# A change to a kernel

A Trainium2 kernel in raw Bass for eight cores. Each change is traced through the code before it is run; then its result is given, and at the end why.

## The inputs

From the reference program:

~~~python
D_MODEL = 1024
BATCH = 8
SEQ = 2048
DEPTH = 2
DEC_BATCH = 128
DEC_SEQ = 8
PAST_LEN = 16384
N_META = 16
D_CONV = D_MODEL
CONV_W = 31
D_POOL = D_MODEL
POOL_WINDOWS = (2, 4, 8, 16)
N_POOL_GROUPS = len(POOL_WINDOWS)
POOL_GC = D_POOL // N_POOL_GROUPS
POOL_MAX = max(POOL_WINDOWS)
D_FF = ((8 * D_MODEL // 3 + 127) // 128) * 128
FFN_CONV_W = 3
D_IN = 2 * D_CONV + D_POOL + 2 * D_MODEL
EPS = 1e-6
def setup_inputs(seed: int = 0) -> dict:
    key = jax.random.key(seed)
    ks = jax.random.split(key, 24)
    f32 = jnp.float32
    nrm = lambda k, shape, s: (jax.random.normal(k, shape, f32) * s)
    return {
        "x_prompt": nrm(ks[0], (BATCH, SEQ, D_MODEL), 1.0),
        "x_sample": nrm(ks[1], (DEC_BATCH, DEC_SEQ, D_MODEL), 1.0),
        "state_conv": nrm(ks[2], (DEPTH, DEC_BATCH, CONV_W - 1, D_CONV), 0.5),
        "state_pool": nrm(ks[3], (DEPTH, DEC_BATCH, POOL_MAX - 1, D_POOL), 1.0),
        "state_ffn": nrm(ks[4], (DEPTH, DEC_BATCH, FFN_CONV_W - 1, 2 * D_FF), 1.0),
        "meta_tokens": nrm(ks[5], (N_META, D_MODEL), 1.0),
        "norm1_g": 1.0 + nrm(ks[6], (DEPTH, D_MODEL), 0.02),
        "w_in": nrm(ks[7], (DEPTH, D_MODEL, D_IN), D_MODEL ** -0.5),
        "conv_dw": nrm(ks[8], (DEPTH, CONV_W, D_CONV), CONV_W ** -0.5),
        "conv_b": nrm(ks[9], (DEPTH, D_CONV), 0.02),
        "ln_g": 1.0 + nrm(ks[10], (DEPTH, D_CONV), 0.02),
        "ln_b": nrm(ks[11], (DEPTH, D_CONV), 0.02),
        "w_conv_out": nrm(ks[12], (DEPTH, D_CONV, D_MODEL), D_CONV ** -0.5),
        "w_pool": nrm(ks[13], (DEPTH, N_POOL_GROUPS, POOL_GC, POOL_GC), POOL_GC ** -0.5),
        "pool_scale": 1.0 + nrm(ks[14], (DEPTH, D_POOL), 0.02),
        "w_out": nrm(ks[15], (DEPTH, D_MODEL, D_MODEL), D_MODEL ** -0.5),
        "norm2_g": 1.0 + nrm(ks[16], (DEPTH, D_MODEL), 0.02),
        "w_up": nrm(ks[17], (DEPTH, D_MODEL, 2 * D_FF), D_MODEL ** -0.5),
        "ffn_dw": nrm(ks[18], (DEPTH, FFN_CONV_W, 2 * D_FF), FFN_CONV_W ** -0.5),
        "w_down": nrm(ks[19], (DEPTH, D_FF, D_MODEL), D_FF ** -0.5),
        "final_g": 1.0 + nrm(ks[20], (D_MODEL,), 0.02),
    }
~~~

## The kernel

This version passes the check below. Parts that the changes do not touch are left out, as marked.

~~~python
import numpy as np
from contextlib import ExitStack
import concourse.bass as bass
import concourse.mybir as mybir
from concourse.bass_utils import run_bass_kernel_spmd
F32 = mybir.dt.float32
BF16 = mybir.dt.bfloat16
AF = mybir.ActivationFunctionType
ALU = mybir.AluOpType
D = 1024
NCH = 8
SEQ = 2048
NMETA = 16
NSEQ = 16
DSEQ = 8
NS = NSEQ * DSEQ
NTOK = NMETA + SEQ + NS
DEPTH = 2
DFF = 2816
NF = 22
CW = 31
CJ = 8
PWIN = (2, 4, 8, 16)
EPS = 1e-6
NSLOT = 6
NRING = 6
TW = 510
MAXT = 1172
V_N1G, V_CB, V_LNG, V_LNB, V_PS, V_N2G, V_FG = 0, 2, 4, 6, 8, 10, 12
NVEC = 13
class Seg:
    def __init__(self, kind, lo, n, pc):
        self.kind, self.lo, self.n, self.pc = kind, lo, n, pc
class Tile:
    def __init__(self, idx, lo, n, segs):
        self.idx, self.lo, self.n, self.segs = idx, lo, n, segs
class Group:
    def __init__(self, idx, p0, pw, has_s):
        self.idx, self.p0, self.pw, self.has_s = idx, p0, pw, has_s
        self.first, self.last = idx == 0, has_s
        self.tg = pw + (NS if has_s else 0)
        self.tiles = [Tile(i, TW * i, TW, [Seg("P", TW * i, TW, 0)]) for i in range(pw // TW)]
        lo = TW * (pw // TW)
        segs = [Seg("P", lo, pw - lo, 0)] if lo < pw else []
        if has_s:
            segs.append(Seg("S", 0, NS, pw - lo))
        if segs:
            self.tiles.append(Tile(len(self.tiles), lo, pw - lo + (NS if has_s else 0), segs))
        self.nt = len(self.tiles)
        self.end = self.nt - 1
GROUPS = [Group(0, 0, 1020, False), Group(1, 1020, 1044, True)]
NPW = 3
NWIN = NPW + NSEQ
class Sig:
    def __init__(self, handle, name, old, step=1):
        self.sem, self.name, self.step = handle, name, step
        self.at = old.at if old else {}
        self.known, self.count = bool(old), 0
    def hit(self, key):
        self.count += self.step
        self.at[key] = self.count
        return self.sem
class Engine:
    def __init__(self, eng):
        self.e, self.seen = eng, {}
    def wait_ge(self, sig, key):
        v = sig.at[key] if sig.known else sig.at.get(key, 0)
        if v > self.seen.get(sig.name, 0):
            self.e.wait_ge(sig.sem, v)
            self.seen[sig.name] = v
SIGS = ("const zsq za zg cv zp wp gb wco ga wo ls uv ug dn "
        "sq sd sga cs zx sgb sgc lsq lm2 lln lsd av ag gl "
        "rs hn fha fsa sha glu fhz fsz shz lvar lna lu lu2 cso et ps pb pm gat xo mask dcv vt1 vt gt1 gt hw hh am xd yf gam").split()
class P:
    def __init__(self, old=None):
        self.nc = nc = bass.Bass("TRN2", target_bir_lowering=False)
        self.es = es = ExitStack()
        self.old = old
        di = lambda name, shape: nc.dram_tensor(name, shape, F32, kind="ExternalInput").ap()
        do = lambda name, shape: nc.dram_tensor(name, shape, F32, kind="ExternalOutput").ap()
        a = self.ap = {}
        a["tokens"] = di("tokens", [128, NCH * NTOK])
        a["old_conv"] = di("old_conv", [DEPTH, NSEQ, 22, D])
        a["old_pool"] = di("old_pool", [DEPTH, NSEQ, 7, D])
        a["state_conv"] = di("state_conv", [DEPTH, 128, NCH * NSEQ * 30])
        a["state_pool"] = di("state_pool", [DEPTH, 128, NCH * NSEQ * 15])
        a["state_ffn"] = di("state_ffn", [DEPTH, 128, 2 * NF * 2 * NSEQ])
        a["vectors"] = di("vectors", [128, NCH * NVEC])
# ... lines 89 to 105 left out
        sb = lambda name, shape, dt=BF16: es.enter_context(nc.sbuf_tensor(name, shape, dt))
        self.bank = [es.enter_context(nc.psum_tensor(f"bank{i}", [128, 512], F32)) for i in range(8)]
# ... lines 108 to 114 left out
        self.mask = sb("mask", [128, 32])
# ... lines 116 to 122 left out
        self.hw = sb("hw", [128, NCH, 10 * NWIN])
        self.hh = [sb(f"hh{l}", [128, NCH, 2]) for l in range(DEPTH)]
        self.sq = [sb(f"sq{i}", [128, 512]) for i in range(3)]
        self.f = [sb(f"f{i}", [128, 512], F32) for i in range(2)]
        self.wsum = [sb(f"wsum{i}", [128, 528], F32) for i in range(2)]
        self.lu = [self.f[1]] + self.wsum
        self.awid = awid = 30 + 1044 + NSEQ * 38
        with ExitStack() as one:
            self.cs = one.enter_context(nc.sbuf_tensor("cs", [128, NCH, MAXT], BF16))
            self.pm = one.enter_context(nc.sbuf_tensor("pm", [128, NCH, MAXT], BF16))
            self.sconv = one.enter_context(nc.sbuf_tensor("sconv", [128, NCH, NSEQ * 30], BF16))
            self.spool = one.enter_context(nc.sbuf_tensor("spool", [128, NCH, NSEQ * 15], BF16))
        self.act = sb("act", [128, NF, MAXT])
        with ExitStack() as two:
            sbt = lambda name, shape, dt=BF16: two.enter_context(nc.sbuf_tensor(name, shape, dt))
            self.acc = [sbt(f"acc{i}", [128, 512], F32) for i in range(4)]
            self.gl = [sbt(f"gl{i}", [128, 512], F32) for i in range(3)]
            self.accg = [sbt(f"accg{i}", [128, 512], F32) for i in range(4)]
        with ExitStack() as ahead:
            self.xa = ahead.enter_context(nc.sbuf_tensor("xahead", [128, NCH, TW], F32))
        with ExitStack() as zero:
            self.ident = zero.enter_context(nc.sbuf_tensor("ident", [128, 128], F32))
        self.zext = [sb(f"zext{i}", [128, 15 + 1044 + NSEQ * 23]) for i in range(2)]
        self.shift = [sb("shift0", [128, 4, awid])]
        self.sg = [sb(f"sg{i}", [128, 512], F32) for i in range(3)]
        with ExitStack() as five:
            self.shift.append(five.enter_context(nc.sbuf_tensor("shift1", [128, 4, awid], BF16)))
        self.lnA = sb("lnA", [128, MAXT], F32)
        self.lnB = sb("lnB", [128, MAXT], F32)
        self.lnrest = sb("lnrest", [128, 4 * awid - 4 * MAXT])
        with ExitStack() as six:
            self.tailF = [six.enter_context(nc.sbuf_tensor(f"tailF{i}", [128, 2 * NF, n], F32)) for i, n in enumerate((2, 2 * NSEQ))]
        self.tailA = [sb(f"tailA{i}", [128, NCH, n], F32) for i, n in enumerate((30, NS))]
        self.tailP = [[sb(f"tailP{i}{j}", [128, n], F32) for j in range(2)] for i, n in enumerate((15, NS))]
        self.et = sb("et", [128, 16], F32)
        self.aful = [sb(f"aext{i}", [128, 3 + awid]) for i in range(2)]
        self.dcv = [sb(f"dcv{i}", [128, CJ * 4, 32]) for i in range(2)]
        self.aext = [b[:, 3:] for b in self.aful]
        was = old.s if old else {}
        self.s = {n: Sig(es.enter_context(nc.semaphore(f"s_{n}")), n, was.get(n)) for n in SIGS}
        dma = lambda n: Sig(es.enter_context(nc.semaphore(n)), n, was.get(n), 16)
        for n in [f"wload{i}" for i in range(NSLOT)] + [f"xpart{t}{k}" for t in range(2) for k in range(4)] + ["pin", "rin0", "rin1", "rina", "xin0", "xin1", "xin2", "yout0", "yout1", "yout2", "yold0", "yold1", "xnew0", "xnew1", "cin0", "cin1", "fin0", "fin1", "pout0", "pout1", "xain", "stin", "sfin", "mout", "fout", "scopy"]:
            self.s[n] = dma(n)
        self.wload = [self.s[f"wload{i}"] for i in range(NSLOT)]
        self.rin = [self.s["rin0"], self.s["rin1"]]
# ... lines 168 to 172 left out
        self.fin = [self.s["fin0"], self.s["fin1"]]
# ... lines 174 to 182 left out
    for G in GROUPS:
# ... lines 184 to 206 left out
def xcols(G, t):
    lo = NCH * (G.p0 + t.lo)
    return slice(lo, lo + NCH * t.n)
def sview(t, G, H):
    w = H + DSEQ
    return t[:, H + G.pw:H + G.pw + NSEQ * w].rearrange("p (s w) -> p s w", w=w)
def ext(t, G, H, seg, back):
    if seg.kind == "P":
        lo = H + seg.lo - back
        return t[:, lo:lo + seg.n]
    return sview(t, G, H)[:, :, H - back:H - back + DSEQ]
def cols(b, seg):
    v = b[:, seg.pc:seg.pc + seg.n]
    return v if seg.kind == "P" else v.rearrange("p (s t) -> p s t", t=DSEQ)
def tails(G, t, H):
    out = []
    for seg in t.segs if G.last else []:
        if seg.kind == "P":
            lo = max(seg.lo, G.pw - H)
            if seg.lo + seg.n > lo:
                out.append((0, seg.pc + lo - seg.lo, seg.lo + seg.n - lo, lo - (G.pw - H)))
        else:
            out.append((1, seg.pc, seg.n, 0))
    return out
def wins(b, w, lo, hi):
    return b.rearrange("p (n k) -> p n k", k=w)[:, :, lo:hi]
def up_cols(b, t, back):
    return b[:, 2 - back:2 - back + t.n] if len(t.segs) == 1 else wins(b[:, 0:10 * NWIN], 10, 2 - back, 10 - back)
def tile_cols(b, t):
    return b[:, 0:t.n] if len(t.segs) == 1 else wins(b[:, 0:t.n], 8, 0, 8)
def mix_units(G):
    return [(2 * q + cc, t) for q in (3, 2, 1, 0) for t in G.tiles for cc in range(2)]
def merge_units(G):
    n = 6 if G.nt == 2 else 4
    return [(d, t) for t in G.tiles for d in range(n)] + [(d, t) for d in range(n, NCH) for t in G.tiles]
def by_tile(G):
    return [(d, t) for t in G.tiles for d in range(NCH)]
def up_units(G):
    return [(f, t) for t in G.tiles for f in (0, 1)] + [(f, t) for f in range(2, NF) for t in G.tiles]
def down_units(G, l):
    n = 4 if G.last and l + 1 == DEPTH else 6
    return [(d, t) for d in range(n) for t in G.tiles] + [(d, t) for t in G.tiles for d in range(n, NCH)]
LN_PLAN = {2: ((0, 8, 5, 6, 1), (7, 2, 12, 14, 1)),
           3: ((0, 8, 5, 6, 1), (7, 1, 16, 17, 1), (18, 2, 23, 25, 2))}
def ab_hook(G, t):
    return LN_PLAN[G.nt][t.idx][2]
def square_hook(G, t, c):
    return LN_PLAN[G.nt][t.idx][0] + c // LN_PLAN[G.nt][t.idx][1]
def applied(G, h):
    done = 0
    for t in G.tiles:
        first, rate = LN_PLAN[G.nt][t.idx][3:]
        n = rate * max(0, h - first + 1)
        if G.nt == 2 and h >= NCH * G.nt:
            n += h - NCH * G.nt + 1
        done += min(NCH, n)
    return done
def ahead_unit(t):
    return (4, 9, 12)[t.idx]
def store_chunk(k):
    return 2 + k
def load_unit(t, k):
    return 1 + 3 * (4 * t.idx + k)
def sq_slot(K, key):
    return K.bk.get(("sq", key), 0)
def pe_program(K):
    nc, pe, S, bk = K.nc, K.pe, K.s, K.bk
    freed = {}
    ring = [0]
    def take(name, b=None):
        if b is None:
            b = ring[0] % NRING
            ring[0] += 1
        bk[name] = b
        if b in freed:
            pe.wait_ge(*freed[b])
        return b
    def norm_sum(kind, G, l, c, t):
        i = (kind, G.idx, l, t.idx, c)
        if kind == "n1" and l == 0 and G.idx > 0:
            b = bk[("ahead", t.idx)] = take(i) if c == 0 else bk[("ahead", t.idx)]
        else:
            b = 6 + t.idx % 2
            if c == 0 and b in freed:
                pe.wait_ge(*freed[b])
        pe.wait_ge(S["sq"], i)
        nc.tensor.matmul(K.bank[b][:, 0:t.n], lhsT=K.onesD[:, :], rhs=K.sq[sq_slot(K, i)][:, 0:t.n],
                         start=(c == 0), stop=(c == NCH - 1)).then_inc(S["zsq"].hit(i), 1)
        freed[b] = (S["sd"], (kind, G.idx, l, t.idx))
    def weight(*tag):
        i = K.wi[tag]
        pe.wait_ge(K.wload[i % NSLOT], i)
        return K.wslot[i % NSLOT]
    def dense(b, w, cc, src, t, sig, key, nkc=8):
        for kc in range(nkc):
            ins = nc.tensor.matmul(K.bank[b][:, 0:t.n], lhsT=w[:, kc, 128 * cc:128 * (cc + 1)], rhs=src[:, kc, t.lo:t.lo + t.n],
                                   start=(kc == 0), stop=(kc == nkc - 1))
        ins.then_inc(S[sig].hit(key), 1)
    pe.wait_ge(S["const"], "all")
    pend = []
    for G in GROUPS:
        g, t0 = G.idx, G.tiles[0]
        for l in range(DEPTH):
# ... lines 310 to 313 left out
            for t in G.tiles:
                four = [(take((nm, g, l, c, t.idx), 6 + (nm == "zg") if (t.idx, c) == (1, 0) else None), nm, w, c)
                        for c in (0, 1) for nm, w in (("za", wa), ("zg", wg))]
                for kc in range(8):
                    pe.wait_ge(S["hn"], ("n1", g, l, t.idx, kc))
                    for b, nm, w, c in four:
                        ins = nc.tensor.matmul(K.bank[b][:, 0:t.n], lhsT=w[:, kc, 128 * c:128 * (c + 1)], rhs=K.h[:, kc, t.lo:t.lo + t.n],
# ... lines 321 to 338 left out
                        norm_sum("n1", G, l, c, G.tiles[1])
            def conv(c):
                r, w = K.shift[c % 2], K.dcv[c % 2]
                pe.wait_ge(S["dcv"], (g, l, c))
                for t in G.tiles:
                    i = (g, l, c, t.idx)
                    b = take(("cv",) + i)
                    pe.wait_ge(K.rin[c % 2], (g, l, c))
                    if c == 0:
                        pe.wait_ge(S["rina"], (g, l))
                    for seg in t.segs:
                        for j in range(CJ):
# ... lines 351 to 355 left out
            def ln_sum(c, t):
                i = (g, l, t.idx, c)
                if c == 0:
                    pe.wait_ge(*freed[6])
                    pe.wait_ge(*freed[7])
                pe.wait_ge(S["cs"], (g, l, c, t.idx))
                nc.tensor.matmul(K.bank[6][:, 0:t.n], lhsT=K.onesD[:, :], rhs=K.cs[:, c, t.lo:t.lo + t.n],
                                 start=(c == 0), stop=(c == NCH - 1))
                pe.wait_ge(S["lsq"], i)
                nc.tensor.matmul(K.bank[7][:, 0:t.n], lhsT=K.onesD[:, :], rhs=K.sq[sq_slot(K, ("ln",) + i)][:, 0:t.n],
                                 start=(c == 0), stop=(c == NCH - 1)).then_inc(S["ls"].hit(i), 1)
                freed[6] = freed[7] = (S["lvar"], (g, l, t.idx))
            for c in range(2, NCH):
# ... lines 369 to 388 left out
            for u, (d, t) in enumerate(mix_units(G)):
# ... lines 390 to 395 left out
                for c2 in range(2):
                    pe.wait_ge(S["pb"], (g, l, d - d % 2 + c2, t.idx))
                dense(b, wp, d % 2, K.pm[:, d - d % 2:d - d % 2 + 2, :], t, "wp", i, nkc=2)
                freed[b] = (S["pm"], i)
# ... lines 400 to 409 left out
            for u, (d, t) in enumerate(merge_units(G), len(mix_units(G))):
# ... lines 411 to 415 left out
                b = take(("wco",) + i)
                pe.wait_ge(S["cso"], (g, l, t.idx, NCH - 1))
                dense(b, wc, d % 2, K.cs, t, "wco", i)
                freed[b] = (S["gam"], i)
                for t2 in G.tiles[1:]:
                    for c in range(NCH):
                        if u == square_hook(G, t2, c) + 1:
                            ln_sum(c, t2)
            for d, t in by_tile(G):
                i = (g, l, d, t.idx)
                wo = weight("wo", g, l, d // 2)
                b = take(("wo",) + i)
                pe.wait_ge(S["gat"], (g, l, NCH - 1, t.idx))
                dense(b, wo, d % 2, K.pm, t, "wo", i)
                freed[b] = (S["xo"], i)
                while len(pend) > (0 if t.idx < 2 else 3):
                    norm_sum(*pend.pop(0))
                pend.append(("n2", G, l, d, t))
            def past_rows(b, fc):
                pe.wait_ge(S["sfin"], l)
                return nc.tensor.matmul(wins(K.bank[b][:, 10 * NPW:10 * NWIN], 10, 0, 2), lhsT=K.identb[:, :],
                                        rhs=wins(K.sffn[:, fc, :], 2, 0, 2), start=False, stop=True)
            def up(b, w, cc, kc, t):
                one = len(t.segs) == 1
                rhs = K.hx[:, kc, t.lo:t.lo + 2 + t.n] if one else K.hw[:, kc, :]
                return nc.tensor.matmul(K.bank[b][:, 0:2 + t.n if one else 10 * NWIN], lhsT=w[:, kc, 128 * cc:128 * (cc + 1)], rhs=rhs,
                                        start=(kc == 0), stop=(kc == 7 and one))
            wv, wg = weight("uv", g, l, 0), weight("ug", g, l, 0)
            for t in G.tiles:
                four = [(take((nm, g, l, f, t.idx), 6 + (nm == "ug") if (t.idx, f) == (1, 1) else None), nm, w, f)
                        for f in (0, 1) for nm, w in (("uv", wv), ("ug", wg))]
                if len(t.segs) > 1:
                    pe.wait_ge(S["hw"], (g, l))
                for kc in range(8):
                    pe.wait_ge(S["hn"], ("n2", g, l, t.idx, kc))
                    for b, nm, w, f in four:
                        ins = up(b, w, f, kc, t)
# ... lines 453 to 470 left out
                    if len(t.segs) > 1:
                        ins = past_rows(b, fc)
                    ins.then_inc(S[nm].hit(i), 1)
                    freed[b] = (S[done], i)
            kind, nl = ("n1", l + 1) if l + 1 < DEPTH else ("fin", 0)
            ahead = l + 1 == DEPTH and not G.last
            for u, (d, t) in enumerate(down_units(G, l)):
                i = (g, l, d, t.idx)
                b = take(("dn",) + i)
                for kc in range(NF):
                    if kc in (0, NF - 2, NF - 1):
                        pe.wait_ge(S["am"], (g, l, max(kc, NF - 3), t.idx))
                    w = weight("dn", g, l, d // 2, kc // 8)
                    ins = nc.tensor.matmul(K.bank[b][:, 0:t.n], lhsT=w[:, kc % 8, 128 * (d % 2):128 * (d % 2 + 1)],
                                           rhs=K.act[:, kc, t.lo:t.lo + t.n], start=(kc == 0), stop=(kc == NF - 1))
                    while kc == 8 and pend and t.idx < 2:
                        norm_sum(*pend.pop(0))
                ins.then_inc(S["dn"].hit(i), 1)
                freed[b] = (S["xd"], i)
                if t.idx < 2:
                    pend.append((kind, G, nl, d, t))
                if ahead:
                    for t2 in GROUPS[g + 1].tiles:
                        if u == ahead_unit(t2):
                            for c in range(NCH):
                                norm_sum("n1", GROUPS[g + 1], 0, c, t2)
            pend += [(kind, G, nl, c, t) for t in G.tiles[2:] for c in range(NCH)]
            while pend and kind == "fin" and G.last:
                norm_sum(*pend.pop(0))
def pair(a, G, t, k):
    lo = NCH * (G.p0 + t.lo) + 2 * k * t.n
    return a[:, lo:lo + 2 * t.n].rearrange("p (c n) -> p c n", n=t.n)
def shifted(queue, landed, key, K, G, c, groups):
    wid = 30 + G.pw + (NSEQ * 38 if G.has_s else 0)
    for q in groups:
        for sh in range(4):
            queue.dma_start(out=K.shift[c % 2][32 * sh:32 * sh + 32, q, 0:wid],
                            in_=K.aful[c % 2][32 * q:32 * q + 32, 3 - sh:3 - sh + wid]).then_inc(landed.hit(key), 16)
def act_program(K):
    nc, act, S, bk = K.nc, K.act_e, K.s, K.bk
    sqs, sgs, accs, accgs, gls, rss = [], [], [], [], [], []
    def square(key, src, n, sig):
        i = len(sqs)
        if i >= 3:
            act.wait_ge(*sqs[i - 3])
        bk[("sq", key)] = i % 3
        nc.scalar.activation(out=K.sq[i % 3][:, 0:n], in_=src, func=AF.Square).then_inc(S[sig].hit(key[1:] if sig == "lsq" else key), 1)
        sqs.append((S["ls"], key[1:]) if sig == "lsq" else (S["zsq"], key))
    def square_x(kind, G, l, c, t):
        square((kind, G.idx, l, t.idx, c), K.x[:, c, t.lo:t.lo + t.n], t.n, "sq")
    def root(kind, G, l, t):
        i = (kind, G.idx, l, t.idx)
        act.wait_ge(S["zsq"], i + (NCH - 1,))
        if kind == "n2":
            act.wait_ge(S["lna"], (G.idx, l, G.end))
        b = bk.get(("ahead", t.idx), 0) if kind == "n1" and l == 0 and G.idx > 0 else 6 + t.idx % 2
        nc.scalar.activation(out=K.f[0][:, 0:t.n], in_=K.bank[b][:, 0:t.n], func=AF.Ln,
                             bias=K.epsc[:, 0:1]).then_inc(S["sd"].hit(i), 1)
        act.wait_ge(S["sd"], i)
        if rss:
            k, G0, l0, t0_ = rss[-1]
            act.wait_ge(*((S["yf"], (G0, t0_, NCH - 1)) if k == "fin" else (S["hn"], rss[-1] + (NCH - 1,))))
        if kind == "n2":
            act.wait_ge(S["cso"], (G.idx, l, G.end, NCH - 1))
        nc.scalar.activation(out=K.f[1][:, 0:t.n], in_=K.f[0][:, 0:t.n], func=AF.Exp, scale=-0.5).then_inc(S["rs"].hit(i), 1)
        rss.append(i)
    def gate(src, name, sig, done, i, n, half=False):
        k = len(sgs)
        if k >= 3:
            act.wait_ge(*sgs[k - 3])
        act.wait_ge(S[src], i)
        bk[("sg", name) + i] = k % 3
        nc.scalar.activation(out=K.sg[k % 3][:, 0:n], in_=K.bank[bk.get((src,) + i, 0)][:, 0:n],
                             func=AF.Tanh if half else AF.Sigmoid, scale=0.5 if half else 1.0).then_inc(S[sig].hit(i), 1)
        sgs.append((S[done], i))
    act.wait_ge(S["const"], "all")
    for G in GROUPS:
        g, t0 = G.idx, G.tiles[0]
        for l in range(DEPTH):
            def pooled(p, t):
# ... lines 551 to 553 left out
                if p < 6:
                    act.wait_ge(S["pb"], (g, l, p + 2, G.end))
                    if not G.last:
                        act.wait_ge(S["shz"], (g, l, p + 2))
                elif l > 0 or g > 0:
                    act.wait_ge(S["hn"], ("n1", g, l, G.end, NCH - 1))
                for kind, pl, m, tl in tails(G, t, 15):
                    if p < 6:
# ... lines 562 to 569 left out
            def conv_out(c):
                for t in G.tiles:
                    i = (g, l, c, t.idx)
                    act.wait_ge(S["cv"], i)
                    nc.scalar.activation(out=K.cs[:, c, t.lo:t.lo + t.n], in_=K.bank[bk.get(("cv",) + i, 0)][:, 0:t.n], func=AF.Identity,
                                         bias=K.vecs[:, c, V_CB + l:V_CB + l + 1]).then_inc(S["cs"].hit(i), 1)
                square_c(c, t0)
            def square_c(c, t):
                act.wait_ge(S["cs"], (g, l, c, t.idx))
                square(("ln", g, l, t.idx, c), K.cs[:, c, t.lo:t.lo + t.n], t.n, "lsq")
            for t in G.tiles:
# ... lines 581 to 590 left out
                        square_x("n1", G, l, c, G.tiles[1])
# ... lines 592 to 594 left out
                for p in (7, 6):
                    pooled(p, t)
            act.wait_ge(S["fha"], (g, l, 0))
            if G.has_s:
                act.wait_ge(S["fsa"], (g, l, 0))
            act.wait_ge(S["glu"], (g, l, 0, G.end))
            shifted(nc.scalar, S["rina"], (g, l), K, G, 0, (2, 3))
            act.wait_ge(S["pin"], "vecs")
            for c in range(2, NCH):
                for t in G.tiles:
                    gate("zg", "a", "sga", "glu", (g, l, c, t.idx), t.n)
                if l == 0 and g > 0:
                    for t in GROUPS[g - 1].tiles:
                        for k in range(4):
                            if c == store_chunk(k):
                                act.wait_ge(S["yf"], (g - 1, t.idx, 2 * k + 1))
                                nc.scalar.dma_start(out=pair(K.ap["y"], GROUPS[g - 1], t, k), in_=K.x[:, 2 * k:2 * k + 2, t.lo:t.lo + t.n]
                                                    ).then_inc(K.yold[t.idx].hit(k), 16)
# ... lines 613 to 616 left out
            def ln_work():
# ... lines 618 to 630 left out
                for t in G.tiles:
                    i = (g, l, t.idx)
                    if h == ab_hook(G, t):
                        act.wait_ge(S["ls"], i + (NCH - 1,))
                        nc.scalar.activation(out=K.lnB[:, t.lo:t.lo + t.n], in_=K.bank[6][:, 0:t.n], func=AF.Copy)
                        nc.scalar.activation(out=K.f[0][:, 0:t.n], in_=K.bank[6][:, 0:t.n], func=AF.Square).then_inc(S["lm2"].hit(i), 1)
                    if h == ab_hook(G, t) + 1:
                        act.wait_ge(S["lvar"], i)
                        nc.scalar.activation(out=K.f[0][:, 0:t.n], in_=K.f[0][:, 0:t.n], func=AF.Ln,
                                             bias=K.epsc[:, 0:1]).then_inc(S["lln"].hit(i), 1)
# ... lines 641 to 646 left out
            def ln_apply(j):
                t, c = G.tiles[j // NCH], j % NCH
                i = (g, l, t.idx, c)
                act.wait_ge(S["lu2"], i)
                nc.scalar.activation(out=K.cs[:, c, t.lo:t.lo + t.n], in_=K.lu[j % 3][:, 0:t.n], func=AF.Silu,
                                     scale=K.vecs[:, c, V_LNG + l:V_LNG + l + 1],
                                     bias=K.vecs[:, c, V_LNB + l:V_LNB + l + 1]).then_inc(S["cso"].hit(i), 1)
            act.wait_ge(S["pin"], "vecs")
            conv_out(6)
# ... lines 656 to 663 left out
            for d, t in by_tile(G):
                act.wait_ge(S["xo"], (g, l, d, t.idx))
                square_x("n2", G, l, d, t)
                if d == NCH - 1:
# ... lines 668 to 676 left out
            def gelu(f, t):
                i = (g, l, f, t.idx)
                k = len(gls)
                if k >= 3:
                    act.wait_ge(*gls[k - 3])
                bk[("gl",) + i] = k % 3
                act.wait_ge(S["gt"], i)
                nc.scalar.activation(out=K.gl[k % 3][:, 0:t.n], in_=K.accg[bk.get(("accg",) + i, 0)][:, 0:t.n],
                                     func=AF.Gelu_apprx_tanh).then_inc(S["gl"].hit(i), 1)
                gls.append((S["am"], i))
# ... lines 687 to 726 left out
def dve_program(K):
    nc, dve, S, bk = K.nc, K.dve, K.s, K.bk
    hns, wsums = [], []
    def norm_chunk(kind, G, l, t, c, x):
        i = (kind, G.idx, l, t.idx)
        v = {"n1": V_N1G + l, "n2": V_N2G + l, "fin": V_FG}[kind]
        dve.wait_ge(S["rs"], i)
        sig, key = ("yf", (G.idx, t.idx, c)) if kind == "fin" else ("hn", i + (c,))
        out, rstd = x if kind == "fin" else K.h[:, c, t.lo:t.lo + t.n], K.f[1][:, 0:t.n]
        if kind == "n2" and len(t.segs) > 1:
            out, x, rstd = wins(K.hw[:, c, :], 10, 2, 10), wins(x, 8, 0, 8), wins(rstd, 8, 0, 8)
        nc.vector.scalar_tensor_tensor(out=out, in0=x, scalar=K.vecs[:, c, v:v + 1], in1=rstd, op0=ALU.mult,
                                       op1=ALU.mult).then_inc(S[sig].hit(key), 1)
        if c == NCH - 1:
            hns.append((S[sig], key))
    def norm_part(kind, G, l, t, chunks):
        for c in chunks:
            norm_chunk(kind, G, l, t, c, K.x[:, c, t.lo:t.lo + t.n])
    def norm(kind, G, l, t, ahead=False):
        for c in range(NCH):
            norm_chunk(kind, G, l, t, c, K.xa[:, c, 0:t.n] if ahead else K.x[:, c, t.lo:t.lo + t.n])
    def past(G, buf, H, hist, sig, key):
        if G.first:
            ins = nc.vector.memset(buf[:, 0:H], 0.0)
        else:
            ins = nc.vector.tensor_copy(out=buf[:, 0:H], in_=hist)
        ins.then_inc(S[sig].hit(key), 1)
    def past_samples(G, l, buf, H, state, sig, key):
        dve.wait_ge(S["stin"], ("p", l))
        nc.vector.tensor_copy(out=sview(buf, G, H)[:, :, 0:H], in_=state.rearrange("p (s r) -> p s r", r=H)).then_inc(S[sig].hit(key), 1)
    def matrices(G, l, c):
        dve.wait_ge(K.cin[l], "cw")
        if c > 1:
            dve.wait_ge(S["cv"], (G.idx, l, c - 2, G.end))
        nc.vector.tensor_tensor(out=K.dcv[c % 2][:], in0=K.mask[:].unsqueeze(1).to_broadcast([128, CJ * 4, 32]),
                                in1=K.cw[l][:, c, :].unsqueeze(2).to_broadcast([128, CJ * 4, 32]),
                                op=ALU.mult).then_inc(S["dcv"].hit((G.idx, l, c)), 1)
    def past_a(G, l, c):
        if c > 1:
            dve.wait_ge(K.rin[c % 2], (G.idx, l, c - 2))
            if c == 2:
                dve.wait_ge(S["rina"], (G.idx, l))
            if not G.last:
                dve.wait_ge(S["sha"], (G.idx, l, c - 2))
        if G.idx > 0:
            dve.wait_ge(S["sha"], (G.idx - 1, l, c))
        nc.vector.memset(K.aful[c % 2][:, 0:3], 0.0)
        past(G, K.aext[c % 2], 30, K.hista[l][:, c, :], "fha", (G.idx, l, c))
# ... lines 775 to 783 left out
        ps = K.vecs[:, d, V_PS:V_PS + DEPTH]
        nc.vector.tensor_scalar(out=ps, in0=ps, scalar1=1.0 / PWIN[d // 2], scalar2=None, op0=ALU.mult).then_inc(S["et"].hit(("scale", d)), 1)
    dve.wait_ge(S["et"], ("scale", NCH - 1))
    for G in GROUPS:
        g = G.idx
        for l in range(DEPTH):
            def past_z(p):
                if p < 6 and not G.last:
                    dve.wait_ge(S["shz"], (g, l, p + 2))
                if g > 0:
                    dve.wait_ge(S["shz"], (g - 1, l, p))
                past(G, K.zext[p % 2], 15, K.histz[l][:, p, :], "fhz", (g, l, p))
            def gated(c, t):
                i = (g, l, c, t.idx)
                dve.wait_ge(S["za"], i)
                dve.wait_ge(S["sga"], i)
                ba, s, ae = K.bank[bk.get(("za",) + i, 0)], K.sg[bk.get(("sg", "a") + i, 0)], K.aext[c % 2]
                for kind, pl, m, tl in tails(G, t, 30):
                    nc.vector.tensor_tensor(out=K.tailA[kind][:, c, tl:tl + m], in0=ba[:, pl:pl + m], in1=s[:, pl:pl + m], op=ALU.mult)
                for seg in t.segs:
                    ins = nc.vector.tensor_tensor(out=ext(ae, G, 30, seg, 0), in0=cols(ba, seg), in1=cols(s, seg), op=ALU.mult)
                ins.then_inc(S["glu"].hit(i), 1)
            def keep_a(c):
                if not G.last:
                    dve.wait_ge(S["glu"], (g, l, c, G.end))
                    nc.vector.tensor_copy(out=K.hista[l][:, c, :], in_=K.aext[c % 2][:, G.pw:G.pw + 30]).then_inc(S["sha"].hit((g, l, c)), 1)
            def keep_z(p):
                if not G.last:
                    dve.wait_ge(S["zx"], (g, l, p, G.end))
                    nc.vector.tensor_copy(out=K.histz[l][:, p, :], in_=K.zext[p % 2][:, G.pw:G.pw + 15]).then_inc(S["shz"].hit((g, l, p)), 1)
# ... lines 814 to 845 left out
                        nc.vector.tensor_tensor(out=o, in0=a, in1=b, op=ALU.add).then_inc(S["ps"].hit(key), 1)
# ... lines 847 to 914 left out
            def ln_work():
                h = hook[0]
                hook[0] += 1
                for t in G.tiles:
                    i = (g, l, t.idx)
                    if h == ab_hook(G, t):
                        dve.wait_ge(S["lm2"], i)
                        dve.wait_ge(S["ls"], i + (NCH - 1,))
                        nc.vector.tensor_tensor(out=K.f[0][:, 0:t.n], in0=K.bank[7][:, 0:t.n], in1=K.f[0][:, 0:t.n],
                                                op=ALU.subtract).then_inc(S["lvar"].hit(i), 1)
                    if h == ab_hook(G, t) + 1:
                        dve.wait_ge(S["lsd"], i)
                        B = K.lnB[:, t.lo:t.lo + t.n]
                        nc.vector.scalar_tensor_tensor(out=B, in0=B, scalar=-1.0,
                                                       in1=K.lnA[:, t.lo:t.lo + t.n], op0=ALU.mult,
                                                       op1=ALU.mult).then_inc(S["lna"].hit(i), 1)
                while hook[1] < min(applied(G, h), NCH * G.nt):
                    ln_apply(hook[1])
                    hook[1] += 1
            def ln_apply(j):
                t, c = G.tiles[j // NCH], j % NCH
                i = (g, l, t.idx, c)
                dve.wait_ge(S["lna"], (g, l, t.idx))
                if j >= 3:
                    dve.wait_ge(S["cso"], (g, l, G.tiles[(j - 3) // NCH].idx, (j - 3) % NCH))
                else:
                    dve.wait_ge(*hns[-1])
                    dve.wait_ge(*wsums[-1])
                u_ = K.lu[j % 3]
                nc.vector.tensor_tensor(out=u_[:, 0:t.n], in0=K.cs[:, c, t.lo:t.lo + t.n], in1=K.lnA[:, t.lo:t.lo + t.n],
                                        op=ALU.mult).then_inc(S["lu"].hit(i), 1)
                dve.wait_ge(S["lu"], i)
                nc.vector.tensor_tensor(out=u_[:, 0:t.n], in0=u_[:, 0:t.n], in1=K.lnB[:, t.lo:t.lo + t.n],
                                        op=ALU.add).then_inc(S["lu2"].hit(i), 1)
            for d, t in mix_units(G):
                if d % 2:
                    for d2 in (d - 1, d):
# ... lines 952 to 954 left out
                        nc.vector.scalar_tensor_tensor(out=K.pm[:, d2, t.lo:t.lo + t.n], in0=K.sg[bk.get(("sg", "b") + i, 0)][:, 0:t.n],
                                                       scalar=1.0, in1=K.bank[bk.get(("wp",) + i, 0)][:, 0:t.n], op0=ALU.add,
                                                       op1=ALU.mult).then_inc(S["pm"].hit(i), 1)
                ln_work()
            for d, t in merge_units(G):
# ... lines 960 to 963 left out
                nc.vector.scalar_tensor_tensor(out=s, in0=s, scalar=1.0, in1=K.bank[bk.get(("wco",) + i, 0)][:, 0:t.n], op0=ALU.add,
                                               op1=ALU.mult).then_inc(S["gam"].hit(i), 1)
                dve.wait_ge(S["gam"], i)
                dve.wait_ge(S["pm"], i)
                nc.vector.scalar_tensor_tensor(out=pm, in0=pm, scalar=K.vecs[:, d, V_PS + l:V_PS + l + 1], in1=s, op0=ALU.mult,
                                               op1=ALU.add).then_inc(S["gat"].hit(i), 1)
                ln_work()
            if not G.first:
                dve.wait_ge(S["hh"], (g - 1, l))
                nc.vector.tensor_copy(out=K.hx[:, :, 0:2], in_=K.hh[l][:])
            for d, t in by_tile(G):
                i = (g, l, d, t.idx)
                x = K.x[:, d, t.lo:t.lo + t.n]
                if l == 0 and g > 0:
                    dve.wait_ge(*((K.xnew[t.idx], 3) if t.idx <= GROUPS[g - 1].end else (K.xin[t.idx], g)))
                dve.wait_ge(S["wo"], i)
                nc.vector.scalar_tensor_tensor(out=x, in0=K.bank[bk.get(("wo",) + i, 0)][:, 0:t.n], scalar=0.5, in1=x, op0=ALU.mult,
                                               op1=ALU.add).then_inc(S["xo"].hit(i), 1)
                if t.idx > 0 and d > 0:
                    b = G.tiles[t.idx - 1]
                    for c in {2: (0,), 3: (1, 2), 4: (3,), 5: (4, 5), 6: (6,), 7: (7,)}.get(d, ()):
                        norm_chunk("n2", G, l, b, c, K.x[:, c, b.lo:b.lo + b.n])
            t = G.tiles[-1]
            dve.wait_ge(S["xo"], (g, l, NCH - 1, t.idx))
            norm("n2", G, l, t)
            dve.wait_ge(S["hn"], ("n2", g, l, t.idx, NCH - 1))
            if not G.last:
                nc.vector.tensor_copy(out=K.hh[l][:], in_=K.hx[:, :, G.pw:G.pw + 2]).then_inc(S["hh"].hit((g, l)), 1)
            else:
                nc.vector.tensor_copy(out=K.hw[:, :, 0:2], in_=K.hx[:, :, t.lo:t.lo + 2])
                for w in range(1, NPW):
                    ins = nc.vector.tensor_copy(out=K.hw[:, :, 10 * w:10 * w + 2], in_=K.hw[:, :, 10 * w - 2:10 * w])
                ins.then_inc(S["hw"].hit((g, l)), 1)
            dve.wait_ge(K.fin[l], "fw")
            def tap(side, name, fc, t, back, sig, key):
                a = tile_cols(K.acc[bk.get(("acc",) + key, 0)] if name == "acc" else K.accg[bk.get(("accg",) + key, 0)], t)
                nc.vector.scalar_tensor_tensor(out=a, in0=up_cols(K.bank[bk.get((side,) + key, 0)], t, back),
                                               scalar=K.fw[l][:, fc, 2 - back:3 - back], in1=a, op0=ALU.mult,
                                               op1=ALU.add).then_inc(S[sig].hit(key), 1)
            for f, t in up_units(G):
                i = (g, l, f, t.idx)
# ... lines 1005 to 1007 left out
                tap("ug", "accg", NF + f, t, 1, "gt1", i)
                dve.wait_ge(S["vt1"], i)
                tap("uv", "acc", f, t, 2, "vt", i)
                dve.wait_ge(S["gt1"], i)
                tap("ug", "accg", NF + f, t, 2, "gt", i)
            kind, nl = ("n1", l + 1) if l + 1 < DEPTH else ("fin", 0)
            ahead = l + 1 == DEPTH and not G.last
            for u, (d, t) in enumerate(down_units(G, l)):
                i = (g, l, d, t.idx)
                x = K.x[:, d, t.lo:t.lo + t.n]
                dve.wait_ge(S["dn"], i)
                nc.vector.tensor_tensor(out=x, in0=K.bank[bk.get(("dn",) + i, 0)][:, 0:t.n], in1=x, op=ALU.add).then_inc(S["xd"].hit(i), 1)
                if ahead:
                    for t2 in GROUPS[g + 1].tiles:
# ... lines 1022 to 1037 left out
def pool_program(K):
    nc, pool, S = K.nc, K.pool, K.s
    P_ = nc.gpsimd
    P_.memset(K.ident[:], 0.0).then_inc(S["const"].hit("zero"), 1)
    pool.wait_ge(S["const"], "zero")
    P_.affine_select(out=K.ident[:], in_=K.ident[:], pattern=[[-1, 128]], compare_op=ALU.not_equal, fill=1.0, base=0,
                     channel_multiplier=1).then_inc(S["const"].hit("ident"), 1)
    pool.wait_ge(S["const"], "ident")
    P_.tensor_copy(out=K.identb[:], in_=K.ident[:])
    P_.memset(K.onesD[:], 1.0 / D)
    for g, win in enumerate(PWIN):
        P_.memset(K.rr[g][:], 1.0).then_inc(S["const"].hit(("r", g)), 1)
        pool.wait_ge(S["const"], ("r", g))
        for t in range(win - 1):
            P_.memset(K.rr[g][:, t:t + 1], float(win) / (t + 1))
    P_.memset(K.epsc[:], EPS).then_inc(S["const"].hit("all"), 1)
    def load_weight(i):
        tag, src, nkc = K.plan[i]
        if i >= NSLOT:
            kind, g, l, q = K.plan[i - NSLOT][0][0:4]
            pool.wait_ge(S[kind], (g, l, 2 * q if kind == "zp" else 2 * q + 1, GROUPS[g].end))
        P_.dma_start(out=K.wslot[i % NSLOT][:, 0:nkc, :].rearrange("p c n -> p (c n)"),
                     in_=src[:, 0:256 * nkc]).then_inc(K.wload[i % NSLOT].hit(i), 16)
    units = [(g, l, f, t) for g in range(len(GROUPS)) for l in range(DEPTH) for f, t in up_units(GROUPS[g])]
    place = {(g, l, f, t.idx): n for n, (g, l, f, t) in enumerate(units)}
    done = [0]
    def gate(n):
        g, l, f, t = units[n]
        i = (g, l, f, t.idx)
        pool.wait_ge(S["vt"], i)
        pool.wait_ge(S["gl"], i)
        P_.tensor_tensor(out=K.act[:, f, t.lo:t.lo + t.n], in0=K.acc[K.bk.get(("acc",) + i, 0)][:, 0:t.n],
                         in1=K.gl[K.bk.get(("gl",) + i, 0)][:, 0:t.n], op=ALU.mult).then_inc(S["am"].hit(i), 1)
    def gate_before(i):
        if i < NSLOT:
            return
        kind, g, l, q = K.plan[i - NSLOT][0][0:4]
        if kind in ("uv", "ug"):
            last = place[(g, l, 2 * q + 1, GROUPS[g].end)]
        elif kind == "dn" and q == 0:
            last = place[(g, l, NF - 1, GROUPS[g].end)] + 1
        else:
            return
        while done[0] < last:
            gate(done[0])
            done[0] += 1
    for i, (tag, _, _) in enumerate(K.plan):
        kind, g, l, q = tag[0:4]
        if i == 0:
            pool.wait_ge(K.xpart[0][1], 0)
        if i == 3:
            pool.wait_ge(K.xpart[1][3], 0)
        gate_before(i)
        if (kind, q) == ("za", 1) and GROUPS[g].has_s:
            pg, pl_ = (g, l - 1) if l else (g - 1, DEPTH - 1)
            if pg >= 0:
                pool.wait_ge(S["dn"], (pg, pl_, NCH - 1, GROUPS[pg].end))
            P_.dma_start(out=K.sconv[:].rearrange("p c n -> p (c n)"), in_=K.ap["state_conv"][l]).then_inc(S["stin"].hit(("c", l)), 16)
            P_.dma_start(out=K.spool[:].rearrange("p c n -> p (c n)"), in_=K.ap["state_pool"][l]).then_inc(S["stin"].hit(("p", l)), 16)
            P_.dma_start(out=K.sffn[:].rearrange("p c n -> p (c n)"), in_=K.ap["state_ffn"][l]).then_inc(S["sfin"].hit(l), 16)
        load_weight(i)
    while done[0] < len(units):
        gate(done[0])
        done[0] += 1
def sp_program(K):
    nc, sp, S, a = K.nc, K.sp, K.s, K.ap
    v3 = lambda t: t.rearrange("p c n -> p (c n)")
    def load_parts(t):
        lo = NCH * t.lo
        for k in range(4):
            nc.sync.dma_start(out=K.x[:, 2 * k:2 * k + 2, t.lo:t.lo + t.n],
                              in_=a["tokens"][:, lo + 2 * k * t.n:lo + 2 * (k + 1) * t.n].rearrange("p (c n) -> p c n", n=t.n)
                              ).then_inc(K.xpart[t.idx][k].hit(0), 16)
    def store_y(G, t, k):
        sp.wait_ge(S["yf"], (G.idx, t.idx, 4 * k + 3))
        lo = NCH * (G.p0 + t.lo) + 4 * k * t.n
        nc.sync.dma_start(out=a["y"][:, lo:lo + 4 * t.n].rearrange("p (c n) -> p c n", n=t.n),
                          in_=K.x[:, 4 * k:4 * k + 4, t.lo:t.lo + t.n]).then_inc(K.yout[t.idx].hit((G.idx, k)), 16)
    nc.sync.dma_start(out=v3(K.vecs[:]), in_=a["vectors"][:, :]).then_inc(S["pin"].hit("vecs"), 16)
    load_parts(GROUPS[0].tiles[0])
    nc.sync.dma_start(out=v3(K.cw[0][:]), in_=a["conv_dw"][0]).then_inc(K.cin[0].hit("cw"), 16)
    sp.wait_ge(K.wload[1], 1)
    load_parts(GROUPS[0].tiles[1])
    nc.sync.dma_start(out=v3(K.fw[0][:]), in_=a["ffn_dw"][0]).then_inc(K.fin[0].hit("fw"), 16)
    nc.sync.dma_start(out=v3(K.cw[1][:]), in_=a["conv_dw"][1]).then_inc(K.cin[1].hit("cw"), 16)
    nc.sync.dma_start(out=v3(K.fw[1][:]), in_=a["ffn_dw"][1]).then_inc(K.fin[1].hit("fw"), 16)
    for G in GROUPS:
        g = G.idx
        for l in range(DEPTH):
            for c in range(NCH):
                if c > 1:
                    sp.wait_ge(S["cv"], (g, l, c - 2, G.end))
                sp.wait_ge(S["fha"], (g, l, c))
                if G.has_s:
                    sp.wait_ge(S["fsa"], (g, l, c))
                sp.wait_ge(S["glu"], (g, l, c, G.end))
                shifted(nc.sync, K.rin[c % 2], (g, l, c), K, G, c, (0, 1) if c == 0 else (0, 1, 2, 3))
                if G.last:
                    p = 7 - c
                    sp.wait_ge(S["zx"], (g, l, p, G.end))
                    nc.sync.dma_start(out=a["npp"][l][:, 15 * p:15 * p + 15], in_=K.tailP[0][p % 2][:]).then_inc(K.pout[p % 2].hit((l, p, 0)), 16)
                    nc.sync.dma_start(out=a["nps"][l][:, NS * p:NS * p + NS], in_=K.tailP[1][p % 2][:]).then_inc(K.pout[p % 2].hit((l, p)), 16)
# ... lines 1140 to 1142 left out
            if G.last:
                nc.sync.dma_start(out=a["ncp"][l], in_=v3(K.tailA[0][:])).then_inc(S["mout"].hit(("ncp", l)), 16)
                nc.sync.dma_start(out=a["ncs"][l], in_=v3(K.tailA[1][:])).then_inc(S["mout"].hit(("ncs", l)), 16)
                sp.wait_ge(S["ag"], (g, l, NF - 1, G.end))
                nc.sync.dma_start(out=a["nfp"][l], in_=v3(K.tailF[0][:])).then_inc(S["fout"].hit(("nfp", l)), 16)
                nc.sync.dma_start(out=a["nfs"][l], in_=v3(K.tailF[1][:])).then_inc(S["fout"].hit(("nfs", l)), 16)
            elif l + 1 == DEPTH:
                N = GROUPS[g + 1]
                for t in N.tiles:
                    if t.idx > G.end:
                        nc.sync.dma_start(out=K.x[:, :, t.lo:t.lo + t.n], in_=a["tokens"][:, xcols(N, t)].rearrange("p (c n) -> p c n", n=t.n)
                                          ).then_inc(K.xin[t.idx].hit(N.idx), 16)
                sp.wait_ge(S["am"], (g, l, NF - 1, G.end))
                for t in N.tiles:
                    if t.idx > 0:
                        sp.wait_ge(S["hn"], ("n1", N.idx, 0, t.idx - 1, NCH - 1))
                    nc.sync.dma_start(out=K.xa[:, :, 0:t.n], in_=a["tokens"][:, xcols(N, t)].rearrange("p (c n) -> p c n", n=t.n)
                                      ).then_inc(S["xain"].hit(t.idx), 16)
# ... lines 1161 to 1172 left out
def emit(old=None):
    K = P(old)
    pe_program(K)
    act_program(K)
    dve_program(K)
    pool_program(K)
    sp_program(K)
    K.es.close()
    return K
def build():
    return emit(emit(None)).nc
# ... lines 1184 to 1188 left out
    def chunks(v):
        v = f(v)
        lead, (r, c) = v.shape[:-2], v.shape[-2:]
        v = np.moveaxis(v.reshape(lead + (r, c // 128, 128)), -1, -3)
        return f(np.swapaxes(v, -1, -2).reshape(lead + (128, c // 128 * r)))
    def blocks(w):
        w = f(w)
        d, r, c = w.shape
        return f(w.reshape(d, r // 128, 128, c // 256, 256).transpose(0, 3, 2, 1, 4).reshape(d, c // 256, 128, r // 128 * 256))
    def unchunk(v, r):
        lead = v.shape[:-2]
        v = v.reshape(lead + (128, -1, r))
        return np.moveaxis(v, -3, -1).swapaxes(-3, -2).reshape(lead + (r, -1))
# ... lines 1202 to 1241 left out
~~~

## The check

Each version is built for the chip and then run in the instruction-level simulator with its race detector on. The run must end, and the outputs must be finite and agree with the reference within bounds. A version can fail by a data race, a semaphore race, a deadlock, NaN or inf, wrong values, a read of memory that it has not written, or a refusal by the build. The simulator fills memory that was never written with NaN and refuses most reads of bytes that still belong to an earlier tile.

## Change 1, to the kernel above

~~~diff
--- before.py
+++ after.py
@@ -70,7 +70,7 @@
             self.seen[sig.name] = v
 SIGS = ("const zsq za zg cv zp wp gb wco ga wo ls uv ug dn "
         "sq sd sga cs zx sgb sgc lsq lm2 lln lsd av ag gl "
-        "rs hn fha fsa sha glu fhz fsz shz lvar lna lu lu2 cso et ps pb pm gat xo mask dcv vt1 vt gt1 gt hw hh am xd yf gam").split()
+        "rs hn fha fsa sha glu fhz fsz shz lvar lna lu lu2 cso et ps pb pm gat xo mask dcv vt1 vt gt1 gt hw hh am xd yf gam na").split()
 class P:
     def __init__(self, old=None):
         self.nc = nc = bass.Bass("TRN2", target_bir_lowering=False)
@@ -149,7 +149,7 @@
             self.shift.append(five.enter_context(nc.sbuf_tensor("shift1", [128, 4, awid], BF16)))
         self.lnA = sb("lnA", [128, MAXT], F32)
         self.lnB = sb("lnB", [128, MAXT], F32)
-        self.lnrest = sb("lnrest", [128, 4 * awid - 4 * MAXT])
+        self.nacc = [sb(f"nacc{i}", [128, TW], F32) for i in range(2)]
         with ExitStack() as six:
             self.tailF = [six.enter_context(nc.sbuf_tensor(f"tailF{i}", [128, 2 * NF, n], F32)) for i, n in enumerate((2, 2 * NSEQ))]
         self.tailA = [sb(f"tailA{i}", [128, NCH, n], F32) for i, n in enumerate((30, NS))]
@@ -248,6 +248,9 @@
     return [(d, t) for d in range(n) for t in G.tiles] + [(d, t) for t in G.tiles for d in range(n, NCH)]
 LN_PLAN = {2: ((0, 8, 5, 6, 1), (7, 2, 12, 14, 1)),
            3: ((0, 8, 5, 6, 1), (7, 1, 16, 17, 1), (18, 2, 23, 25, 2))}
+NADD = 6
+def added(kind, G, l, t):
+    return t.idx < 2 and not (kind == "n1" and l == 0)
 def ab_hook(G, t):
     return LN_PLAN[G.nt][t.idx][2]
 def square_hook(G, t, c):
@@ -283,15 +286,21 @@
         return b
     def norm_sum(kind, G, l, c, t):
         i = (kind, G.idx, l, t.idx, c)
+        first = NADD - 1 if added(kind, G, l, t) else 0
+        if c < first:
+            return
         if kind == "n1" and l == 0 and G.idx > 0:
             b = bk[("ahead", t.idx)] = take(i) if c == 0 else bk[("ahead", t.idx)]
         else:
             b = 6 + t.idx % 2
-            if c == 0 and b in freed:
+            if c == first and b in freed:
                 pe.wait_ge(*freed[b])
-        pe.wait_ge(S["sq"], i)
+        if added(kind, G, l, t) and c == NADD - 1:
+            pe.wait_ge(S["na"], i)
+        else:
+            pe.wait_ge(S["sq"], i)
         nc.tensor.matmul(K.bank[b][:, 0:t.n], lhsT=K.onesD[:, :], rhs=K.sq[sq_slot(K, i)][:, 0:t.n],
-                         start=(c == 0), stop=(c == NCH - 1)).then_inc(S["zsq"].hit(i), 1)
+                         start=(c == first), stop=(c == NCH - 1)).then_inc(S["zsq"].hit(i), 1)
         freed[b] = (S["sd"], (kind, G.idx, l, t.idx))
     def weight(*tag):
         i = K.wi[tag]
@@ -428,7 +437,7 @@
                 pe.wait_ge(S["gat"], (g, l, NCH - 1, t.idx))
                 dense(b, wo, d % 2, K.pm, t, "wo", i)
                 freed[b] = (S["xo"], i)
-                while len(pend) > (0 if t.idx < 2 else 3):
+                while len(pend) > (3 if t.idx > 1 else pend[0][3] == NADD - 1 if pend else 0):
                     norm_sum(*pend.pop(0))
                 pend.append(("n2", G, l, d, t))
             def past_rows(b, fc):
@@ -483,7 +492,7 @@
                     w = weight("dn", g, l, d // 2, kc // 8)
                     ins = nc.tensor.matmul(K.bank[b][:, 0:t.n], lhsT=w[:, kc % 8, 128 * (d % 2):128 * (d % 2 + 1)],
                                            rhs=K.act[:, kc, t.lo:t.lo + t.n], start=(kc == 0), stop=(kc == NF - 1))
-                    while kc == 8 and pend and t.idx < 2:
+                    while kc in (8, 16) and pend and t.idx < 2 and (kc == 16 or pend[0][3] != NADD - 1):
                         norm_sum(*pend.pop(0))
                 ins.then_inc(S["dn"].hit(i), 1)
                 freed[b] = (S["xd"], i)
@@ -509,15 +518,15 @@
 def act_program(K):
     nc, act, S, bk = K.nc, K.act_e, K.s, K.bk
     sqs, sgs, accs, accgs, gls, rss = [], [], [], [], [], []
-    def square(key, src, n, sig):
+    def square(key, src, n, sig, early=False):
         i = len(sqs)
         if i >= 3:
             act.wait_ge(*sqs[i - 3])
         bk[("sq", key)] = i % 3
         nc.scalar.activation(out=K.sq[i % 3][:, 0:n], in_=src, func=AF.Square).then_inc(S[sig].hit(key[1:] if sig == "lsq" else key), 1)
-        sqs.append((S["ls"], key[1:]) if sig == "lsq" else (S["zsq"], key))
+        sqs.append((S["ls"], key[1:]) if sig == "lsq" else (S["na" if early else "zsq"], key))
     def square_x(kind, G, l, c, t):
-        square((kind, G.idx, l, t.idx, c), K.x[:, c, t.lo:t.lo + t.n], t.n, "sq")
+        square((kind, G.idx, l, t.idx, c), K.x[:, c, t.lo:t.lo + t.n], t.n, "sq", added(kind, G, l, t) and c < NADD - 1)
     def root(kind, G, l, t):
         i = (kind, G.idx, l, t.idx)
         act.wait_ge(S["zsq"], i + (NCH - 1,))
@@ -1068,6 +1077,20 @@
         pool.wait_ge(S["gl"], i)
         P_.tensor_tensor(out=K.act[:, f, t.lo:t.lo + t.n], in0=K.acc[K.bk.get(("acc",) + i, 0)][:, 0:t.n],
                          in1=K.gl[K.bk.get(("gl",) + i, 0)][:, 0:t.n], op=ALU.mult).then_inc(S["am"].hit(i), 1)
+    adds, last_add = [], []
+    def add_squares(count):
+        for _ in range(min(count, len(adds))):
+            kind, G, l, c, t = adds.pop(0)
+            i = (kind, G.idx, l, t.idx, c)
+            sq, acc = K.sq[sq_slot(K, i)][:, 0:t.n], K.nacc[t.idx][:, 0:t.n]
+            if last_add:
+                pool.wait_ge(*last_add.pop())
+            pool.wait_ge(S["sq"], i)
+            if c == 0:
+                P_.tensor_copy(out=acc, in_=sq).then_inc(S["na"].hit(i), 1)
+            else:
+                P_.tensor_tensor(out=sq if c == NADD - 1 else acc, in0=acc, in1=sq, op=ALU.add).then_inc(S["na"].hit(i), 1)
+            last_add.append((S["na"], i))
     def gate_before(i):
         if i < NSLOT:
             return
@@ -1088,6 +1111,19 @@
         if i == 3:
             pool.wait_ge(K.xpart[1][3], 0)
         gate_before(i)
+        G = GROUPS[g]
+        if (kind, q) == ("uv", 1):
+            adds += [("n2", G, l, c, t) for c, t in by_tile(G) if t.idx < 2 and c < NADD]
+            add_squares(NADD + 2 if G.end == 1 else 2 * NADD)
+        elif (kind, q) in (("ug", 1), ("uv", 2)):
+            add_squares(2)
+        elif kind == "dn" and tag[4] == 0 and q > 1:
+            if q == 2:
+                nk, nl = ("n1", l + 1) if l + 1 < DEPTH else ("fin", 0)
+                adds += [(nk, G, nl, c, t) for c, t in down_units(G, l) if t.idx < 2 and c < NADD]
+            add_squares(2 * (q - 1))
+        elif kind == "za" and q < 2:
+            add_squares(5 - 4 * q)
         if (kind, q) == ("za", 1) and GROUPS[g].has_s:
             pg, pl_ = (g, l - 1) if l else (g - 1, DEPTH - 1)
             if pg >= 0:
@@ -1099,6 +1135,7 @@
     while done[0] < len(units):
         gate(done[0])
         done[0] += 1
+    add_squares(len(adds))
 def sp_program(K):
     nc, sp, S, a = K.nc, K.sp, K.s, K.ap
     v3 = lambda t: t.rearrange("p c n -> p (c n)")
~~~

### Trace

1. The hunks, in order.
 - `SIGS` gains `na`.
 - `lnrest` goes; `nacc0`, `nacc1` [128, 510] F32 stand in its place.
 - `NADD = 6` and `added(...)`: tiles 0 and 1, except `n1` of layer 0.
 - `norm_sum` skips c<5, starts the bank at c=5, and waits on `na` there.
 - The two PE pop loops (wo, down) delay a pending c=5.
 - `square` takes its ring release from `na` for c<5.
 - Pool gains `add_squares` and calls placed by weight tag, plus a final flush.

2. Space and overlay. `awid` = 30+1044+608 = 1682. `lnrest` held (6728-4688)·2 = 4080 bytes; two accumulators hold 2·510·4 = 4080. No growth. However, `shift1` (4·1682·2 = 13456 bytes) is freed by `five` before lnA, lnB (9376 together) and this region are allocated, so `nacc` lies over the end of `shift1`. Both directions need an order.

3. Does the first `nacc` write of n2 come after the last conv read of `shift1`? The copy waits `S["sq"]` for n2 c=0; that square waits `xo`, which waits `wo`, incremented by a PE matmul behind all the conv matmuls. The Trainium skill's TensorE page says matmuls complete in program order. The conv itself waited `K.rin[c % 2]`, so the DMA writes are older as well. This direction holds.

4. Does the next `shift1` DMA come after the last `nacc` read? `shifted` for c=1 waits `glu` (g,l,1,end), hence za matmuls of that layer. PE has waited on `na` of c=5 for both tiles in the previous down phase: with n=6, c5t0 is popped at kc 16 of unit (5,t1), and c5t1 at kc 16 of (6,t0). That covers fin of group 0 too, since the pops occur in its own down loop. After fin of group 1 no conv follows. Ordered.

5. Slots of the square ring. c<5: Pool reads, and ACT's reuse waits `na`. c=5: Pool writes `sq` in place (`out=sq if c == NADD - 1`), PE waits `na`, reads, and increments `zsq`; ACT's reuse waits that `zsq`. c=6,7: as before. Is any `zsq` key for c<5 on an added tile still waited on, which would be a KeyError in the second emit? `root` uses c=7 and `sqs` now picks `na` for them. In the printed lines none remains.

6. Pool's own chain: each add first waits the previous add's `na`, so accumulation and the next group's copy are ordered. Operands are F32 and BF16 in SBUF, legal for GpSimd; width 510 equals `t.n` for tiles 0 and 1 of both groups. The sum of six squares is rounded once to bf16, in the scale of the rounding the squares already have. `start=(c == first)` clears the bank at c=5, and the `freed` wait moved with it.

7. Does the delay in the wo loop drop an item? With pend=[5], the threshold is True, 1>1 is false; then [5,6] gives 2>1 and pops 5, then [6] against False pops. At (7,t1) c=5 is popped; what remains is (7,t1), as before. In down, kc 16 empties the list, so again only the newest is left.

8. Deadlock in n2. Group 0: at `uv` 1, Pool adds 8, t0 c0..5 and t1 c0,c1. PE then needs only wo weights, which precede uv0. `weight_plan` is left out, but with four wo, uv0, ug0 and six slots, the uv1 load waits wo (1,t1), ug1 waits (3,t1), and uv2's adds c4,c5 come before its own load. PE first needs `na` c5t1 at (7,t1), after (3,t1). The t0 sum is wholly ahead of any load wait on t1. Group 1 adds all 12 at uv1, needing only xo (5,t1) and squares. The order `by_tile` matches ACT's loop `for d, t in by_tile(G)`.

9. Deadlock in down, n=6, two tiles. At dn q=2: c0 t0,t1, needing d=0 (weights q0 loaded). Loads of q2 wait dn(1,t1). At q=3: c1,c2 for both tiles, needing d=2, which uses q1. Loads of q3 wait dn(3,t1). In layer 0 ACT may stall at square c4t1 on `na` c3t0, but PE and DVE go on: there `xd` up to (5,t0) does not need ACT. At za 0: c3t0,c3t1,c4t0,c4t1,c5t0, needing d=5 through q2, before a load that waits dn(5,t1); PE's wait inside (5,t1) is for c5t0, already issued. Then c5t1 at za 1.

10. Is za 1 reached in time? PE waits c5t1 in (6,t0). Loads with offset 0..2 after q3 reuse q2's slots and wait dn(5,end); offset 3 would wait dn(7,end). `add_squares` runs before its own load, and before the `stin` wait on dn. So za 1 at offset 3 or less is safe: za0, zg0, one zp, za1 fits. The plan is unseen; `zp` work on p=7,6 right after c=0,1 suggests just that order. This is the open point.

11. Ahead squares, at units 4, 9, 12. At 4 the ring needs `na` up to c1t1, issued at q=3 after dn(1,t1), which is unit 3: done. At 9 it needs at most c4t0, issued at za 0 after dn(3,t1): done. At 12 it needs `zsq` of c5t1, popped at kc 16 of unit 12, before the ahead sums. ACT's place for them is left out; the older code needed them before that unit's own square.

12. Group 1, layer 1, n=4: adds by `down_units` give c4t0,c5t0,c4t1,c5t1 last; the final `add_squares(len(adds))` takes six after all loads, the last of which waits dn(3,t2). PE waits c5t0 only in (6,t0). No cycle. With three tiles in layer 0, c5t1 is popped at (6,t0), after dn(5,t2).

13. Weighing. No unordered access was found. The riskiest new access is `nacc` over `shift1`, closed by `pe.wait_ge(S["na"], i)` ahead of the za matmuls that `glu` waits on. The remaining doubt is a deadlock if the unseen plan puts more loads between za 0 and za 1. The forecast is that it passes.

Verdict before the run: it passes the check (chance of passing: 77 in 100).

### Result

The version passed the check. It also gave the right result on a Trainium2 chip.

## Why change 1 passed

A near version deadlocked:

~~~text
DeadlockException: Deadlock detected!
simulate(): machine quiescent with 5 timeline(s) still parked — deadlock:
  Core 0: PE waits for PL, PL waits for PE.
  Core 0: PE is stuck at I-2899 (EventSemaphore, just before kernel.py:302): s_na (Sem161) is 22 and must be >= 23. PL I-24666 (TensorTensor, kernel.py:1092) would add 1, but comes 6 instructions after I-24660, where PL is stuck; 73 more instructions would add to it.
  Core 0: PL is stuck at I-24660 (EventSemaphore, just before kernel.py:1068): s_dn (Sem114) is 11 and must be >= 12. PE I-2913 (Matmult, kernel.py:493) would add 1, but comes 14 instructions after I-2899, where PE is stuck; 68 more instructions would add to it.
[cut]
~~~

From that version to this one:

~~~diff
--- before.py
+++ after.py
@@ -438,5 +438,5 @@
                 dense(b, wo, d % 2, K.pm, t, "wo", i)
                 freed[b] = (S["xo"], i)
-                while len(pend) > (0 if t.idx < 2 else 3):
+                while len(pend) > (3 if t.idx > 1 else pend[0][3] == NADD - 1 if pend else 0):
                     norm_sum(*pend.pop(0))
                 pend.append(("n2", G, l, d, t))
@@ -493,5 +493,5 @@
                     ins = nc.tensor.matmul(K.bank[b][:, 0:t.n], lhsT=w[:, kc % 8, 128 * (d % 2):128 * (d % 2 + 1)],
                                            rhs=K.act[:, kc, t.lo:t.lo + t.n], start=(kc == 0), stop=(kc == NF - 1))
-                    while kc == 8 and pend and t.idx < 2:
+                    while kc in (8, 16) and pend and t.idx < 2 and (kc == 16 or pend[0][3] != NADD - 1):
                         norm_sum(*pend.pop(0))
                 ins.then_inc(S["dn"].hit(i), 1)
@@ -1115,5 +1115,5 @@
         if (kind, q) == ("uv", 1):
             adds += [("n2", G, l, c, t) for c, t in by_tile(G) if t.idx < 2 and c < NADD]
-            add_squares(NADD + 2)
+            add_squares(NADD + 2 if G.end == 1 else 2 * NADD)
         elif (kind, q) in (("ug", 1), ("uv", 2)):
             add_squares(2)
@@ -1124,5 +1124,5 @@
             add_squares(2 * (q - 1))
         elif kind == "za" and q < 2:
-            add_squares(4 - 2 * q)
+            add_squares(5 - 4 * q)
         if (kind, q) == ("za", 1) and GROUPS[g].has_s:
             pg, pl_ = (g, l - 1) if l else (g - 1, DEPTH - 1)
~~~

The pass holds at the order of Pool's adds against its weight loads. Pool runs one queue, and `load_weight` waits `dn` before it reuses a slot that held a down weight. That rule comes from the code; the message confirms the cycle.

In the near version PE wants `s_na` 23: twelve n2 adds, then the eleventh of the next twelve, c=5 of tile 0. Pool had issued 2 at dn q=2, 4 at q=3 and `4 - 2 * q` = 4 at za 0, so 12 + 10 = 22. Its next wait was `dn` 12, unit (5, tile 1) in group 0, layer 0. PE raises that with `ins.then_inc(S["dn"].hit(i), 1)` only after the pop inside the same unit, which waits for 23. The missing add I-24666 stood six instructions behind I-24660.

`add_squares(5 - 4 * q)` puts c=5 of tile 0 into za 0, before that load: 12 + 11 = 23. The last add, c=5 of tile 1, stays at za 1; PE asks for it in (6, tile 0), after `dn` 12.

`NADD + 2 if G.end == 1 else 2 * NADD` does the same for three tiles: with 8 adds, the uv 1 load would wait wo (1, tile 2) while PE, before it, waited for c=5 of tile 1 (not run).

The trace in hindsight. The forecast was right. Step 9 decided it: it put "c5t0" at za 0, "before a load that waits dn(5,t1)", which recounts to `na` 23 and is where the near version stopped. Step 8 closed the three-tile case, all 12 adds at uv 1. Steps 8 and 10 rested on `weight_plan`, which is left out, and step 11 on ACT's unseen place for the ahead squares. The pass settles step 10's doubt: za 1 comes early enough. In the near run I-24666 follows the stuck wait by six instructions, which likely means three loads and two waits before it, in line with offset 3.

To carry over. When adds are moved onto the Pool queue that also loads weights, count for each PE wait how many adds Pool has issued before the first load that waits for the `dn` or `wo` of that PE unit or a later one. Do the count for each number of tiles per group.
